# A change to a kernel

A Trainium2 kernel in raw Bass. Each change is traced through the code before it is run; then its result is given, and at the end why.

## The inputs

From the reference program:

~~~python
D_MODEL = 1024
BATCH = 1
SEQ = 2048
DEPTH = 1
DEC_BATCH = 8
DEC_SEQ = 8
PAST_LEN = 8192
PAGE_SIZE = 128
MIX_WIDTH = D_MODEL
ATT_WIDTH = MIX_WIDTH // 2
HEAD_DIM = 64
N_HEADS = ATT_WIDTH // HEAD_DIM
POOL_WIDTH = MIX_WIDTH - ATT_WIDTH
POOL_WINDOWS = (2, 4, 8, 16)
N_POOL_GROUPS = len(POOL_WINDOWS)
POOL_GROUP_DIM = POOL_WIDTH // N_POOL_GROUPS
MAX_WINDOW = max(POOL_WINDOWS)
IN_WIDTH = 3 * ATT_WIDTH + N_HEADS + POOL_WIDTH
D_FF = ((8 * D_MODEL // 3 + 127) // 128) * 128
CONV_WIDTH = 3
Q_BLOCK = 128
LN_EPS = 1e-5
ATTN_SCALE = HEAD_DIM ** -0.5
ALPHA = (2 * DEPTH) ** 0.25
BETA = (8 * DEPTH) ** -0.25
FORGET_BIAS_MIN = 3.0
FORGET_BIAS_MAX = 10.0
FORGET_W_SCALE = 0.1
NEG_INF = -1e30
kernel_name = "hymba_fox_pool_convffn_step"
~~~

The reference program's inputs, by name, type and shape:

~~~text
x_prompt: float32 [1, 2048, 1024]
x_sample: float32 [8, 8, 1024]
cache_k: float32 [1, 640, 128, 8, 64]
cache_v: float32 [1, 640, 128, 8, 64]
cache_logf: float32 [1, 640, 128, 8]
state_pool: float32 [1, 8, 15, 512]
state_conv: float32 [1, 8, 2, 5632]
page_table: int32 [8, 64]
w_in: float32 [1, 1024, 2056]
b_f: float32 [1, 8]
w_pool: float32 [1, 4, 128, 128]
pool_scale: float32 [1, 512]
w_out: float32 [1, 1024, 1024]
ln1_g: float32 [1, 1024]
ln1_b: float32 [1, 1024]
w_up: float32 [1, 1024, 5632]
b_up: float32 [1, 5632]
w_conv: float32 [1, 3, 5632]
b_conv: float32 [1, 5632]
w_down: float32 [1, 2816, 1024]
ln2_g: float32 [1, 1024]
ln2_b: float32 [1, 1024]
~~~

## The kernel

This version passes the check below. Parts that the changes do not touch are left out, as marked.

~~~python
from contextlib import ExitStack
import numpy as np
import concourse.bass as bass
from concourse import mybir
F32 = mybir.dt.float32
BF16 = mybir.dt.bfloat16
F32R = mybir.dt.float32r
I32 = mybir.dt.int32
ALU = mybir.AluOpType
ACT = mybir.ActivationFunctionType
AXX = mybir.AxisListType.X
P = 128
D = 1024
DC = D // P
SEQ = 2048
NB, NT = 8, 8
S = NB * NT
H, HD = 8, 64
AW = H * HD
AC = AW // P
# ... lines 21 to 26 left out
FC = FF // P
PAGE = 128
NPG = 64
# ... lines 30 to 36 left out
TB = 512
# ... lines 38 to 43 left out
    def sb(self, name, shape, dt=F32):
        return self.ctx.enter_context(self.nc.sbuf_tensor(f"{self.tag}_{name}", shape, dt))
    def ps(self, name, shape, dt=F32):
        return self.ctx.enter_context(self.nc.psum_tensor(f"{self.tag}_ps_{name}", shape, dt))
    def sem(self, name):
        self.sems.append(self.nc.alloc_semaphore(name=f"{self.tag}_{name}"))
        return self.sems[-1]
# ... lines 51 to 56 left out
        self.eng, self.sem, self.base, self.n = eng, sem, 0, 0
# ... lines 58 to 63 left out
def stage_project(nc, io, sc, persist):
# ... lines 65 to 80 left out
    with ExitStack() as ctx:
# ... lines 82 to 88 left out
        qk = early[:, 0:2048].rearrange("p (a c t) -> p a c t", a=4, c=AC)
# ... lines 90 to 97 left out
        latep, ids, after = m.sb("latep", [P, P]), m.sb("ids", [P, 4], I32), m.sb("after", [P, H])
        ps_x = m.ps("x", [P, 2, 512])
        ps_p = m.ps("p", [P, BANKS, 512])
        ps_t = m.ps("t", [P, 3, 512])
# ... lines 102 to 125 left out
        def _(sp):
# ... lines 127 to 151 left out
            for t in range(TILES):
                row, rows = prow[:, t % 2, :], slice(t * P, (t + 1) * P)
# ... lines 154 to 412 left out
        def _(pool):
# ... lines 414 to 421 left out
            for t in range(TILES):
# ... lines 423 to 425 left out
                row = prow[:, t % 2, :]
# ... lines 427 to 445 left out
def load_head(sp, sc, persist, h):
    qs, ks, q2, k2, head_in = (persist[n] for n in ("qs", "ks", "q2", "k2", "head_in"))
    par, c, rows = h % 2, h // 2, slice((h % 2) * HD, (h % 2 + 1) * HD)
# ... lines 449 to 455 left out
def stage_gates_pool(nc, io, sc, persist):
    with ExitStack() as ctx:
# ... lines 458 to 465 left out
        before = m.sb("before", [P, P])
# ... lines 467 to 487 left out
        ps_s = m.ps("s", [P, 512])
# ... lines 489 to 656 left out
def stage_attention(nc, io, sc, persist):
# ... lines 658 to 662 left out
    PIECE, HALF = 512, 1024
    PBUF = 4
    PAIRS, NAT_AFTER = NTR // 2, 2
    SBANKS, TBANKS = 3, 4
    EARLY, EXP_AFTER = 3, 2
# ... lines 668 to 672 left out
    def halves(n, r):
# ... lines 674 to 688 left out
    for n in range(NGR - 1):
        coming, last_step = parts_of(n + 1), steps[n] - 1
        columns = [pieces(n + 1, r)[j][1] for r, j in coming]
        made = 0
        for (r, j), w in zip(coming, columns):
            at = min(last_step, made * max(1, steps[n] - EARLY) // sum(columns))
# ... lines 695 to 725 left out
    with ExitStack() as ctx:
# ... lines 727 to 730 left out
        row = m.sb("row", [P, 2, 4, SEQ])
        p_hi, p_lo = m.sb("p_hi", [P, PBUF, 512], F32R), m.sb("p_lo", [P, PBUF, 512], F32R)
        oT = persist["raw"][0][:, :].rearrange("p (a d) -> p a d", a=2)
        both = m.sb("both", [P, HD])
        least, lowest = m.sb("least", [P, 4, 4, 4]), m.sb("lowest", [P, 4, 4])
        total, rec = m.sb("total", [P, 4, 4, 2]), m.sb("rec", [P, 4, 4])
        ps_s = m.ps("s", [P, SBANKS, PIECE])
        ps_t = m.ps("t", [P, TBANKS, 512])
        ps_o = m.ps("o", [P, 512])
        v_in = [m.sem("v_in0"), m.sem("v_in1")]
        c_in, logf_out = m.sem("c_in"), m.sem("logf_out")
        s_done, s_copied, least_ready, exp_done = m.sem("s_done"), m.sem("s_copied"), m.sem("least_ready"), m.sem("exp_done")
        t_done, hi_done, t_free, pv_done = m.sem("t_done"), m.sem("hi_done"), m.sem("t_free"), m.sem("pv_done")
# ... lines 744 to 766 left out
        def _(pe):
            def logits(n, r, j):
# ... lines 769 to 797 left out
            def times_v(i):
                n, k = turns[i]
                h, o = groups[n][0], skip(i) * P
                pe.wait_ge(t_free, tick_of[i] + 1)
                if n % 4 == 0 and k == 0:
                    pe.wait_ge(v_in[h % 2], 16 * (h // 2 + 1))
                if k == 0 and n:
                    pe.wait_ge(o_copied, n)
                nc.tensor.matmul(ps_o[:, o:512], v[:, h % 2, k, :], p_hi[:, i % PBUF, o:512], start=k == 0, stop=False,
                                 skip_group_check=True)
                nc.tensor.matmul(ps_o[:, o:512], v[:, h % 2, k, :], p_lo[:, i % PBUF, o:512], start=False,
                                 stop=k == steps[n] - 1, skip_group_check=True).then_inc(pv_done, 1)
# ... lines 810 to 834 left out
        def _(dve):
# ... lines 836 to 849 left out
            def rest(i):
                o = skip(i) * P
                dve.wait_ge(hi_done, i + 1)
                if i >= PBUF:
                    dve.wait_ge(pv_done, i - PBUF + 1)
                nc.vector.tensor_tensor(p_lo[:, i % PBUF, o:512], ps_t[:, tick_of[i] % TBANKS, o:512],
                                        p_hi[:, i % PBUF, o:512].bitcast(F32), ALU.subtract).then_inc(t_free, 1)
            def normalise(n):
                h, g = groups[n]
                dve.wait_ge(exp_done, exps_until(n, 1))
                if len(halves(n, 3)) > 1:
                    nc.vector.tensor_tensor(total[:, n % 4, :, 0], total[:, n % 4, :, 0], total[:, n % 4, :, 1], ALU.add)\
                        .then_inc(summed, 1)
                    dve.wait_ge(summed, sum(len(halves(k, 3)) > 1 for k in range(n + 1)))
# ... lines 864 to 885 left out
        def _(act):
            def exp(n, r, j):
                o, w = halves(n, r)[j]
                act.wait_ge(s_copied, copied(n, r))
                bias = least[:, n % 4, r, 0:1]
                if len(pieces(n, r)) > 1:
                    act.wait_ge(least_ready, many_of[n, r])
                    bias = lowest[:, n % 4, r:r + 1]
                if n >= 4:
                    act.wait_ge(rec_ready, n - 3)
                nc.scalar.activation(row[:, n % 2, r, o:o + w], row[:, n % 2, r, o:o + w], ACT.Exp, bias=bias, scale=-1.0,
                                     accum_out=total[:, n % 4, r, j:j + 1]).then_inc(exp_done, 1)
            def high(i):
                o = skip(i) * P
                act.wait_ge(t_done, i + 1)
                if i >= PBUF:
                    act.wait_ge(pv_done, i - PBUF + 1)
                nc.scalar.copy(p_hi[:, i % PBUF, o:512], ps_t[:, tick_of[i] % TBANKS, o:512]).then_inc(hi_done, 1)
            def o_out(n):
                act.wait_ge(pv_done, first_t[n + 1])
                if n >= 2:
                    act.wait_ge(nat_done, n - 1)
                nc.scalar.copy(oT[:, n % 2, :], ps_o[:, :]).then_inc(o_copied, 1)
# ... lines 909 to 920 left out
class Norm:
    def __init__(self, nc, m, gain, shift):
        self.nc, self.gain, self.shift = nc, gain, shift
# ... lines 924 to 927 left out
        self.rows_in, self.gained = m.sem("rows_in"), m.sem("gained")
    STEPS = 7
    def vector(self, dve, link, r, n, k, rows):
# ... lines 931 to 937 left out
        nc.vector.tensor_scalar(var, mv[0:rows, k, 1:2], EPS, None, ALU.add).then_inc(self.var_ready, 1)
# ... lines 939 to 944 left out
        dve.wait_ge(self.rows_in, 32)
        link(nc.vector.scalar_tensor_tensor(r, r, mv[0:rows, k, 0:1], self.gain[0:rows, :], ALU.subtract, ALU.mult))
        nc.vector.scalar_tensor_tensor(r, r, inv, self.shift[0:rows, :], ALU.mult, ALU.add).then_inc(self.gained, 1)
# ... lines 948 to 953 left out
def stage_mix_prompt(nc, io, sc, persist):
# ... lines 955 to 957 left out
    with ExitStack() as ctx:
# ... lines 959 to 965 left out
        gain, shift = m.sb("gain", [P, D]), m.sb("shift", [P, D])
        norm = Norm(nc, m, gain, shift)
# ... lines 968 to 990 left out
        def _(sp):
# ... lines 992 to 1007 left out
            sp.dma_start(gain[:, :], io["ln1_g"].partition_broadcast(P).rearrange("p a d -> p (a d)")).then_inc(norm.rows_in, 16)
            sp.dma_start(shift[:, :], io["ln1_b"].partition_broadcast(P).rearrange("p a d -> p (a d)")).then_inc(norm.rows_in, 16)
# ... lines 1010 to 1014 left out
        def _(pe):
# ... lines 1016 to 1021 left out
            def normed_transposes(t):
                pe.wait_ge(norm.gained, t + 1)
# ... lines 1024 to 1105 left out
        def _(dve):
# ... lines 1107 to 1124 left out
            for t in range(TILES):
                par = t % 2
                row = r[:, par, :]
# ... lines 1128 to 1151 left out
class BlockNorm:
    def __init__(self, nc, m, n, gain, shift, stats, mv, inv):
        self.nc, self.n, self.gain, self.shift, self.stats, self.mv, self.inv = nc, n, gain, shift, stats, mv, inv
        self.var, self.root, self.t1 = (m.sb(x, [P, n]) for x in ("var", "root", "t1"))
        self.measured, self.var_ready, self.root_ready = m.sem("measured"), m.sem("var_ready"), m.sem("root_ready")
        self.rows_in, self.gained = m.sem("rows_in"), m.sem("gained")
        self.chain = m.sem("norm_chain")
    def moments(self, row, w, k):
        self.nc.vector.bn_stats(self.stats[:, k, w, :], row).then_inc(self.measured, 1)
# ... lines 1161 to 1171 left out
    def invert(self, dve, link, b):
# ... lines 1173 to 1175 left out
        link(nc.vector.reciprocal(inv, root))
        link(nc.vector.tensor_tensor(t1, inv, inv, ALU.mult))
# ... lines 1178 to 1186 stand in the diff
        link(last)
        for w, row in enumerate(halves):
            last = nc.vector.scalar_tensor_tensor(row, row, self.inv[:, k:k + 1], self.shift[:, w * 512:(w + 1) * 512],
                                                  ALU.mult, ALU.add)
        last.then_inc(self.gained, 1)
def stage_ffn_decode(nc, io, sc, persist):
    N, TPB, RAW, UN, PARTS = TB, TB // P, 3, NPG // 4, NPG // 4 + 1
    KR, GR = 3, 3
    SWEEPS = D // 512
    UPH, DOWNH = 4 * FC, SWEEPS * FC
    LATE = FC - TPB
# ... lines 1198 to 1201 left out
    NK = NB * UN
    def where(q):
# ... lines 1204 to 1206 left out
        return b, i, (i - UPH + (i - UPH) // FC * LATE) % FC, None, (i - UPH) // FC
    def is_up(q):
        return q % HB < UPH
# ... lines 1210 to 1221 stand in the diff
            for x in ((1, 2, 3, 4) if s < NB else (1, 2)):
                at[q] = ("X", s, x)
                q += 1
        assert q <= NQ, (q, NQ)
        return at
    step_at = decode_places()
    def part(s, u):
        return PARTS * s + 1 + u
# ... lines 1230 to 1236 stand in the diff
        raw = persist["raw"] + [m.sb("raw2", [P, D])]
        w_hi, w_lo = m.sb("w_hi", [P, 4, 512], F32R), m.sb("w_lo", [P, 4, 512], F32R)
# ... lines 1239 to 1246 left out
        rows = [r[:, :, :], g[:, LATE:FC, :]]
        hist = m.sb("hist", [P, FC, 2, 2])
# ... lines 1249 to 1270 stand in the diff
        hi_done, lo_done, w_used = m.sem("hi_done"), m.sem("lo_done"), m.sem("w_used")
        x_hi_done, x_lo_done = m.sem("x_hi_done"), m.sem("x_lo_done")
        up_out, halos, tails, tap0, taps = m.sem("up_out"), m.sem("halos"), m.sem("tails"), m.sem("tap0"), m.sem("taps")
        gelu_done, prod_done, chain = m.sem("gelu_done"), m.sem("prod_done"), m.sem("chain")
        g_hi_done, g_lo_done = m.sem("g_hi_done"), m.sem("g_lo_done")
        y_done, r_late_in = m.sem("y_done"), m.sem("r_late_in")
        y_read, stored, hist_ready, state_out = m.sem("y_read"), m.sem("stored"), m.sem("hist_ready"), m.sem("state_out")
        k_in = [m.sem(f"k_in{i}") for i in range(KR)]
# ... lines 1279 to 1281 left out
        k_turned, s_done, s_copied, exp_done = m.sem("k_turned"), m.sem("s_done"), m.sem("s_copied"), m.sem("exp_done")
        t_done, t_copied, pv_done = m.sem("t_done"), m.sem("t_copied"), m.sem("pv_done")
# ... lines 1284 to 1299 left out
        MOMENTS_AT, ROOT_AT, SCALE_AT = (1, 3), 5, (7, 9, 11, 13)
# ... lines 1301 to 1310 left out
        def _(sp):
# ... lines 1312 to 1324 left out
            def load_x(b, k):
                if k == 0:
                    sp.wait_ge(w_used, HB * (b - 1) + UPH)
                sp.dma_start(x_lo[:, :, k * P:(k + 1) * P].bitcast(F32), sc["x1T"][TPB * b + k]).then_inc(x_in, 16)
            def load_r(b, w):
                src = sc["x1"][TB * b:TB * (b + 1), w * 512:(w + 1) * 512].rearrange("(t p) c -> p t c", p=P)
                if w == 0:
                    sp.wait_ge(stored, 16 * 2 * TPB * b)
                    sp.dma_start(rows[0], src).then_inc(r_in, 16)
                else:
                    sp.wait_ge(g_lo_done, SWEEPS * FC * b + FC + TPB)
                    sp.dma_start(rows[1], src).then_inc(r_late_in, 16)
            sp.dma_start(ids[:, :], io["page_ids"]).then_inc(ids_in, 16)
            load_w(2)
# ... lines 1339 to 1348 stand in the diff
                    sp.wait_ge(w_used, HB * b + UPH)
                    sp.dma_start(rs, io["x_sample"].rearrange("b t d -> (b t) d")).then_inc(mix_in, 16)
                    sp.dma_start(pool_s, sc["poolT"][TILES, :, :, 0:S]).then_inc(mix_in, 16)
                    for row, name in ((gain1, "ln1_g"), (shift1, "ln1_b")):
                        sp.dma_start(row, io[name].partition_broadcast(S).rearrange("p a d -> p (a d)")).then_inc(mix_in, 16)
                    sp.wait_ge(s_copied, NK)
# ... lines 1355 to 1357 left out
                if not is_up(q):
                    if down(q) in X_LOAD_AT and b + 1 < BLOCKS:
                        load_x(b + 1, X_LOAD_AT.index(down(q)))
# ... lines 1361 to 1363 left out
                        load_r(b, 1)
            def load_sample(n):
# ... lines 1366 to 1371 stand in the diff
            for n in range(2, 7):
                load_sample(n)
            sp.wait_ge(lo_done, NQ)
            load_sample(7)
            sp.wait_ge(g_lo_done, SWEEPS * FC * BLOCKS)
# ... lines 1377 to 1381 left out
            sp.wait_ge(stored, 16 * 2 * TPB * (BLOCKS - 1))
        @block.tensor
        def _(pe):
# ... lines 1385 to 1400 left out
            def down_half(q, b, k):
                pos, G, (hi, lo) = k % FC, SWEEPS * b + k // FC, g_split(k)
                pe.wait_ge(lo_done, q + 1)
                pe.wait_ge(g_lo_done, SWEEPS * FC * b + k + 1)
                for i in range(TPB):
                    if pos == 0 and G:
                        pe.wait_ge(y_read, TPB * (G - 1) + i + 1)
# ... lines 1408 to 1410 left out
                    if pos == FC - 1 and i + 1 < TPB:
                        last.then_inc(y_done, 1)
                last.then_inc(w_used, 1)
# ... lines 1414 to 1438 stand in the diff
                n = UN * s + u
                pe.wait_ge(t_copied, part(s, u) + 1)
                pe.wait_ge(v_in[n % 2], 64 * (n // 2 + 1))
# ... lines 1442 to 1448 stand in the diff
            def between(s, x):
                if x == 1:
                    if s:
                        pe.wait_ge(lp_ready, s)
                        for st in range(2):
                            last = nc.tensor.matmul(ps_t[:, 2 * P:2 * P + 1], lsel[:, st, :], lp[:, st:st + 1],
                                                    start=st == 0, stop=st == 1)
                        last.then_inc(sum_pe, 1)
                    if s < NB:
                        pe.wait_ge(top_ready, s + 1)
                        pe.wait_ge(t_copied, PARTS * s)
                        nc.tensor.transpose(ps_t[0:2, 0:P], mx[:, :], ident[:, :]).then_inc(top_pe, 1)
                if x == 2:
# ... lines 1462 to 1469 left out
                    if s < NB:
                        nc.tensor.transpose(ps_t[:, P:2 * P], mxe[:, :], ident[:, :]).then_inc(mxe_pe, 1)
# ... lines 1472 to 1477 left out
                if x == 4:
                    pe.wait_ge(t_copied, PARTS * s + 1)
# ... lines 1480 to 1484 left out
                    last.then_inc(pv_done, 1)
            def mix_sample():
# ... lines 1487 to 1490 left out
                for c in range(0, DC, 2):
                    for hf in range(2):
                        for k in (c, c + 1):
                            out = ps_u[k % 2 * S:(k % 2 + 1) * S, hf, :]
                            rows_in = attT_s[:, k, :] if k < AC else pool_s[:, k - AC, :]
# ... lines 1496 to 1498 left out
            for q in range(NQ):
# ... lines 1500 to 1509 left out
                if q in step_at:
                    kind, s, u = step_at[q]
                    if kind == "T":
# ... lines 1513 to 1522 stand in the diff
            pe.wait_ge(osb_ready, NB)
            for c in range(DC):
                last = nc.tensor.transpose(ps_d[:, c * S:(c + 1) * S], rs[:, c * P:(c + 1) * P], ident[0:S, 0:S])
            last.then_inc(xs_turned, 1)
        @block.scalar
        def _(act):
# ... lines 1529 to 1535 left out
            def round_x(b, c):
                if c == 0:
                    act.wait_ge(x_in, 16 * TPB * b)
# ... lines 1539 to 1568 left out
            def exp(s, u):
                act.wait_ge(s_copied, UN * (s + 1))
                act.wait_ge(nbias_ready, s + 1)
                act.wait_ge(t_done, part(s, u))
                for st in range(2):
                    last = nc.scalar.activation(ecur[:, st, :].rearrange("p (t j) -> p j t", j=4),
                                                logits[:, st, u * P:(u + 1) * P].rearrange("p (j t) -> p j t", j=4), ACT.Exp,
                                                bias=nbias[:, st:st + 1], scale=SCALE, accum_out=sums[:, st, u + 1:u + 2])
                last.then_inc(exp_done, 1)
# ... lines 1578 to 1590 left out
            for q in range(NQ):
# ... lines 1592 to 1596 left out
                if not is_up(q):
                    if down(q) + 2 < SWEEPS * FC:
                        round_g(b, down(q) + 2)
                    if down(q) in X_SPLIT_AT and b + 1 < BLOCKS:
                        round_x(b + 1, 2 * X_SPLIT_AT.index(down(q)))
                elif hf == 1:
                    up_done(q, b, f, gv)
                if b and i == ROOT_AT:
# ... lines 1605 to 1612 stand in the diff
                        exp(s, 0)
                if q == ROW_AT[0]:
                    act.wait_ge(mix_used, DC // 2)
                    nc.scalar.copy(odd_sum, ps_u[S:2 * S, :, :].rearrange("p a c -> p (a c)")).then_inc(odd_ready, 1)
                if q == ROW_AT[1]:
                    act.wait_ge(var_s_ready, 1)
                    nc.scalar.activation(norm.root[0:S, 0:1], norm.var[0:S, 0:1], ACT.Sqrt).then_inc(root_s_ready, 1)
# ... lines 1620 to 1622 left out
        def _(dve):
            links, norm_links = Link(dve, chain), Link(dve, norm.chain)
# ... lines 1625 to 1633 left out
            def rest_of_g(b, k):
                dve.wait_ge(g_hi_done, SWEEPS * FC * b + k + 1)
                hi, lo = g_split(k)
                nc.vector.tensor_tensor(lo, g[:, chunk(k), :], hi.bitcast(F32), ALU.subtract).then_inc(g_lo_done, 1)
# ... lines 1638 to 1644 left out
            def gate(b, f):
                nf = FC * b + f
                dve.wait_ge(gelu_done, nf + 1)
# ... lines 1648 to 1653 stand in the diff
            def residual(q, b, w):
                if w == 0:
# ... lines 1656 to 1658 left out
                for i in range(TPB):
                    if i + 1 < TPB:
                        dve.wait_ge(y_done, (TPB - 1) * (SWEEPS * b + w) + i + 1)
                    else:
                        dve.wait_ge(w_used, q + 1)
                    row = rows[w][:, i, :]
                    nc.vector.scalar_tensor_tensor(row, row, ALPHA, ps_y[:, i, :], ALU.mult, ALU.add).then_inc(y_read, 1)
# ... lines 1666 to 1684 stand in the diff
                    dve.wait_ge(exp_done, PARTS * s)
                    if s >= 2:
                        dve.wait_ge(sum_pe, s - 1)
                    nc.vector.reduce_sum(lp[:, :], sums[:, :, :], AXX).then_inc(lp_ready, 1)
                if s < NB:
# ... lines 1690 to 1692 left out
                    nc.vector.tensor_copy(logits[:, :, NPG * 32:], snew[:, s, :, :]).then_inc(new_copied, 1)
                    nc.vector.reduce_max(tops[:, :, 0], snew[:, s, :, :], AXX).then_inc(unit_top, 1)
                    dve.wait_ge(unit_top, s + 1)
                    dve.wait_ge(s_copied, UN * (s + 1))
                    dve.wait_ge(new_copied, s + 1)
                    nc.vector.reduce_max(mx[:, :], tops[:, :, :], AXX).then_inc(top_ready, 1)
# ... lines 1699 to 1711 stand in the diff
            def between(s, x):
                if x == 1:
                    if s < NB:
                        dve.wait_ge(top_pe, s + 1)
                    if s:
                        dve.wait_ge(sum_pe, s)
                        nc.vector.reciprocal(rec[:, :], ps_t[:, 2 * P:2 * P + 1]).then_inc(rec_ready, 1)
                        dve.wait_ge(rec_ready, s)
                        dve.wait_ge(pv_done, PARTS * s)
                        if s >= 2:
                            dve.wait_ge(turned_pe, s - 1)
                        nc.vector.tensor_scalar(osb[:, :], ps_o, rec[:, 0:1], None, ALU.mult).then_inc(osb_ready, 1)
                    if s < NB:
                        nc.vector.reduce_max(mxb[:, :].rearrange("s (h q) -> s h q", h=4),
                                             ps_t[0:2, 0:P].rearrange("s (h b q) -> s h q b", h=4, b=4), AXX).then_inc(mxb_ready, 1)
# ... lines 1727 to 1732 left out
                if x == 2:
                    if s < NB:
                        dve.wait_ge(mxe_pe, s + 1)
                    if s:
                        dve.wait_ge(turned_pe, s)
                        for hh in range(2):
                            half = slice(64 * hh, 64 * hh + 64)
# ... lines 1740 to 1743 left out
                    if s < NB:
                        if s:
                            dve.wait_ge(exp_done, PARTS * s)
                        nc.vector.tensor_scalar(nbias[:, :], ps_t[:, P:P + 2], -SCALE, None, ALU.mult).then_inc(nbias_ready, 1)
                if x == 3:
                    dve.wait_ge(t_done, PARTS * s + 1)
                    if s:
                        dve.wait_ge(pv_done, PARTS * (s - 1) + 1)
                    nc.vector.reduce_sum(ptn[:, :, :].rearrange("k s (h q) -> k s h q", h=4),
                                         ps_t[0:32, 0:2 * P].rearrange("k (s h b q) -> k s h q b", s=2, h=4, b=4), AXX)\
                        .then_inc(t_copied, 1)
            nc.vector.memset(mxe[:, :], 0.0).then_inc(cleared, 1)
            dve.wait_ge(cleared, 1)
# ... lines 1757 to 1762 stand in the diff
                    low(q + 3)
                if i in (UPH - 4, UPH - 2):
# ... lines 1765 to 1781 left out
                if b and i in MOMENTS_AT:
                    first = 2 * MOMENTS_AT.index(i)
                    measure(b - 1, 1, first)
                    measure(b - 1, 1, first + 1)
                    if first + 2 == TPB:
                        norm.variance(dve, norm_links, b - 1)
# ... lines 1788 to 1807 stand in the diff
                if q == ROW_AT[0]:
                    dve.wait_ge(mix_in, 64)
# ... lines 1810 to 1813 left out
                    norm_links(last)
                    dve.wait_ge(odd_ready, 1)
                    norm_links(nc.vector.tensor_tensor(rs, rs, odd_sum, ALU.add))
                if q == ROW_AT[1]:
# ... lines 1818 to 1821 left out
                    nc.vector.tensor_scalar(norm.var[0:S, 0:1], mv_s[0:S, 1:2], EPS, None, ALU.add).then_inc(var_s_ready, 1)
# ... lines 1823 to 1833 left out
        def _(pool):
            def load_k(half):
                s, first = half // (2 * UN), 2 * half
                _, pages = nc.values_load_multi_w_load_instructions(
                    ids[0:1, first:first + 2], engines=(mybir.EngineType.Pool,), min_val=0, max_val=NPOOL - 1)
                if half >= KR:
                    pool.wait_ge(k_turned, half - KR + 1)
                for j in range(2):
                    pool.dma_start(kin[:, half % KR, j, :], io["cache_k"][ds(pages[j], 1), :, :].rearrange("a t c -> (a t) c"))\
                        .then_inc(k_in[half % KR], 16)
            def load_bias(n):
                s, u = n // UN, n % UN
                if n >= 2:
                    pool.wait_ge(s_copied, n - 1)
                page = s % 2 * NPG + 4 * u
                for st in range(2):
                    terms = sc["wT"][s // 2, 16 * st:16 * st + 16, page:page + 4, :].rearrange("r p k -> r (p k)")
                    pool.dma_start(forget[:, n % 2, st, :], terms.unsqueeze(1).to_broadcast([16, NT, P]))\
                        .then_inc(forget_in[n % 2], 16)
# ... lines 1853 to 1856 left out
            def spread_q(s):
                if s:
                    pool.wait_ge(s_done, UN * s)
# ... lines 1860 to 1862 left out
                for b in range(4):
                    part = slice(b * 32, (b + 1) * 32)
                    last = nc.gpsimd.tensor_copy(qbd[part, :, b * NT:(b + 1) * NT], qs[part, :, :])
                last.then_inc(q_ready, 1)
            def load_vnew(s):
                if s:
                    pool.wait_ge(pv_done, PARTS * (s - 1) + 1)
                pool.dma_start(vnew[:, :], io["v_sample"][32 * (s // 4):32 * (s // 4) + 32, :]).then_inc(vn_in, 16)
            def load_v(n):
                _, pages = nc.values_load_multi_w_load_instructions(
                    ids[0:1, 4 * n:4 * n + 4], engines=(mybir.EngineType.Pool,), min_val=0, max_val=NPOOL - 1)
                if n >= 2:
                    pool.wait_ge(pv_done, part((n - 2) // UN, (n - 2) % UN) + 1)
                for j in range(4):
                    pool.dma_start(vin[j:P:4, n % 2, :, :],
                                   io["cache_v"][ds(pages[j], 1), :, :].rearrange("a (b t) c -> (a t) b c", b=4))\
                        .then_inc(v_in[n % 2], 16)
            def finish(b, k):
                n = TPB * b + k
                pool.wait_ge(norm.gained, n + 1)
                for w in range(SWEEPS):
                    pool.dma_start(io["y_prompt"][n * P:(n + 1) * P, w * 512:(w + 1) * 512], rows[w][:, k, :]).then_inc(stored, 16)
            nc.gpsimd.memset(hist[:, :, :, :], 0.0).then_inc(hist_ready, 1)
            load_q(0)
            nc.gpsimd.memset(qbd[:, :, :], 0.0).then_inc(q_zero, 1)
            pool.wait_ge(ids_in, 16)
            load_k(0)
            load_k(1)
            spread_q(0)
            load_bias(0)
            load_bias(1)
            load_vnew(0)
# ... lines 1895 to 1900 stand in the diff
                    finish(q // HB - 1, SCALE_AT.index(i))
# ... lines 1902 to 1924 stand in the diff
    N, T, RAW, CV, UNIT = S, NT, 16, 4, 2048
    PAIRS, QUADS = FC // 2, (FC // 2 + 1) // 2
# ... lines 1927 to 1931 left out
    with ExitStack() as ctx:
        m = Mem(nc, ctx, "S")
        ident, r, x_all = persist["ident"], persist["rs"][:, :], persist["xs_all"]
        gain2, shift2 = persist["gain2"], persist["shift2"]
        rows = [persist["r_first"], persist["g"][:, FC - TB // P:FC, :]]
# ... lines 1937 to 1950 left out
        var_ready, root_ready, gained = m.sem("var_ready"), m.sem("root_ready"), m.sem("gained")
# ... lines 1952 to 1960 left out
        def _(pool):
            for k in range(TB // P):
                t = TILES - TB // P + k
                pool.wait_ge(rows_done, k + 1)
                for w in range(2):
                    pool.dma_start(io["y_prompt"][t * P:(t + 1) * P, w * 512:(w + 1) * 512], rows[w][:, k, :]).then_inc(y_out, 16)
            pool.wait_ge(y_out, 16 * 2 * (TB // P))
        @block.sync
        def _(sp):
# ... lines 1970 to 1986 left out
            sp.wait_ge(gained, 1)
# ... lines 1988 to 2030 left out
        def _(act):
# ... lines 2032 to 2037 left out
            def add_bias(quad):
                act.wait_ge(turned, quad + 1)
                for j in pairs_of(quad):
                    for i in range(2):
                        for gv in range(2):
                            at, f = (2 * i + gv) * P + j % 2 * N, 2 * j + i
# ... lines 2044 to 2078 left out
            nc.scalar.copy(hist, h[:, :, :, :, T:T + 2]).then_inc(tails, 1)
# ... lines 2080 to 2084 left out
        def _(dve):
# ... lines 2086 to 2125 left out
            link(nc.vector.reciprocal(all_inv, block_root))
            link(nc.vector.tensor_tensor(block_t, all_inv, all_inv, ALU.mult))
# ... lines 2128 to 2133 stand in the diff
            dve.wait_ge(halos, 1)
            for quad in range(1, QUADS + 2):
# ... lines 2136 to 2161 left out
            nc.vector.scalar_tensor_tensor(r, r, inv[0:N, :], shift2[0:N, :], ALU.mult, ALU.add).then_inc(gained, 1)
def constants():
# ... lines 2164 to 2175 left out
    hs, b, q = r // 32, r // 8 % 4, r % 8
# ... lines 2177 to 2195 left out
def build(nc, io, sc):
    with ExitStack() as outer:
        m = Mem(nc, outer, "all")
        masks = m.sb("masks", [P, P])
        persist = {"ident": m.sb("ident", [P, P]), "identb": masks[:, 0:P // 2].bitcast(BF16),
                   "causal": masks[:, P // 2:P].bitcast(BF16), "q_seq": masks[:, :].rearrange("p (f q) -> p f q", q=NT)}
# ... lines 2202 to 2217 left out
        with ExitStack() as kept:
# ... lines 2219 to 2238 left out
            persist["odd_sum"] = over_x("odd_sum", 3584, [S, D])
            persist["gain1"], persist["shift1"] = over_x("gain1", 1024, [S, D]), over_x("shift1", 2048, [S, D])
            persist["pool_s"] = over_x("pool_s", 3072, [P, G, S])
            persist["xs_all"], persist["rs"] = over_x("xs_all", 4608, [P, DC, S]), over_x("rs", 5120, [S, D])
            persist["gs"] = over_x("gs", 0, [P, FC, S])
            persist["s_coef"], persist["s_small"] = over_x("s_coef", 2816, [P, FC, 2, 5]), over_x("s_small", 3048, [P, 32])
            nm = Mem(nc, kept, "N")
# ... lines 2246 to 2253 stand in the diff
            def over_g(name, at, shape):
                return nc.alloc_sbuf_tensor_at("N_" + name, shape, F32, offset=g_at + 4 * at)
            def over_dec(name, at, shape):
                return nc.alloc_sbuf_tensor_at("N_" + name, shape, F32, offset=dec_at + 4 * at)
            persist["lent"] = [over_x("lent0", 0, [P, D]), over_x("lent1", 6144, [P, D]), over_x("lent2", 7168, [P, D])]
            persist["lent"] += [over_dec(f"lent{3 + k}", k * D, [P, D]) for k in range(5)]
# ... lines 2260 to 2265 stand in the diff
            stage_sample(nc, io, sc, persist)
OUTPUTS = {"y_prompt": (SEQ, D), "y_sample": (S, D), "k_prompt": (SEQ, AW), "v_prompt": (SEQ, AW),
           "logf_prompt": (SEQ, H), "pool_prompt": (MAXW - 1, PW), "conv_prompt": (P, FC, 2, 2),
           "k_sample": (S, AW), "v_sample": (S, AW), "logf_sample": (S, H),
           "pool_sample": (NB, MAXW - 1, PW), "conv_sample": (P, FC, 2, NB, 2)}
SCRATCH = {"qk": (4, AC, P, SEQ), "v": (H, P, TILES, P), "wfold": (G, P, D), "q_s": (S, AW), "aug": (H, 4, SEQ),
           "poolT": (TILES + 1, P, G, P), "x1": (SEQ, D), "x1T": (TILES, P, DC, P),
# ... lines 2273 to 2289 left out
    io = {name: nc.dram_tensor(name, x.shape, mybir.dt.from_np(x.dtype), kind="ExternalInput").ap()
          for name, x in arrays.items()}
# ... lines 2292 to 2303 left out
~~~

## The check

Each version is built for the chip and then run in the instruction-level simulator with its race detector on. The run must end, and the outputs must be finite and agree with the reference within bounds. A version can fail by a data race, a semaphore race, a deadlock, NaN or inf, wrong values, a read of memory that it has not written, or a refusal by the build. The simulator fills memory that was never written with NaN and refuses most reads of bytes that still belong to an earlier tile.

## Change 1, to the kernel above

~~~diff
--- before.py
+++ after.py
@@ -1178,9 +1178,9 @@
         link(nc.vector.tensor_tensor(t1, t1, var, ALU.mult))
         link(nc.vector.tensor_scalar(t1, t1, -0.5, 1.5, ALU.mult, ALU.add))
         link(nc.vector.tensor_tensor(inv, inv, t1, ALU.mult))
-    def scale_rows(self, dve, link, halves, k):
+    def scale_rows(self, dve, link, halves, b, k):
         nc = self.nc
-        dve.wait_ge(self.rows_in, 32)
+        dve.wait_ge(self.rows_in, 32 * (b + 1))
         for w, row in enumerate(halves):
             last = nc.vector.scalar_tensor_tensor(row, row, self.mv[:, k, 0:1], self.gain[:, w * 512:(w + 1) * 512],
                                                   ALU.subtract, ALU.mult)
@@ -1210,12 +1210,18 @@
     def decode_places():
         at, q = {}, 6
         for s in range(NB + 1):
-            names = ("Q", "R") if s == 0 else ("T", "E", "QV") if s < NB else ("T", "V")
-            for u in range(UN):
+            if s == 0:
+                names = (("Q", 0, 0), ("R", 0, 0), ("K", 0, 0), None)
+            elif s < NB:
+                names = (("T", -1, 0), ("E", -1, 0), ("T", -1, 1), ("E", -1, 1), ("QV", 0, 0), ("K", 0, 0))
+            else:
+                names = (("T", -1, 0), ("E", -1, 0), ("T", -1, 1), ("V", -1, 0))
+            for u in range(0, UN, 2):
                 if 0 < s and is_up(q):
                     q += -(q % HB) % 4
-                for name in names:
-                    at[q] = (name, s if name in ("Q", "R", "QV") else s - 1, u)
+                for entry in names:
+                    if entry:
+                        at[q] = (entry[0], s + entry[1], u + entry[2])
                     q += 1
             if is_up(q):
                 q += -(q % HB) % 4
@@ -1230,7 +1236,8 @@
     with ExitStack() as ctx:
         m = Mem(nc, ctx, "F")
         ident, snew, attT_s = persist["ident"], persist["snew"], persist["attT_s"]
-        gain, shift = persist["gain2"], persist["shift2"]
+        GAIN = LATE - 4
+        gain, shift = (persist["g"][:, f:f + 2, :].rearrange("p f t -> p (f t)") for f in (GAIN, GAIN + 2))
         norm = BlockNorm(nc, m, TPB, gain, shift, persist["stats"], persist["mv"], persist["inv"])
         x_hi, x_lo = persist["x_hi"], persist["x_lo"]
         r = persist["r_first"]
@@ -1249,22 +1256,22 @@
         ps_u = m.ps("u", [P, 2, 512])
         ps_y = m.ps("y", [P, TPB, 512])
         kin = persist["dec"][:, 0:3072].rearrange("p (k j c) -> p k j c", k=KR, j=2)
-        kt = persist["dec"][:, 3072:5120].rearrange("p (a b) -> p a b", a=16)
+        kt = [persist["dec"][:, 3072:5120].rearrange("p (a b) -> p a b", a=16), persist["dec"][:, 13376:15424].rearrange("p (a b) -> p a b", a=16)]
         vin = persist["dec"][:, 5120:9216].rearrange("p (a b c) -> p a b c", a=2, b=4)
-        vnew = m.sb("vnew", [32, AW])
+        vnew_ids = m.sb("vnew_ids", [P, AW])
+        vnew, ids = vnew_ids[0:32, :], vnew_ids[64:65, 0:NB * NPG].bitcast(I32)
         qs, qbd, forget = persist["q_seq"], m.sb("qbd", [P, 16, 32]), m.sb("forget", [P, 2, 2, P])
         logits = persist["dec"][:, 9216:13376].rearrange("p (a k) -> p a k", a=2)
         ecur, enew = m.sb("ecur", [P, 2, P]), persist["enew"]
-        pt, ptn = m.sb("pt", [P, 2, 4, 32]), m.sb("ptn", [32, 2, 32])
+        pt, ptn = m.sb("pt", [P, 2, 2, 4, 32]), m.sb("ptn", [32, 2, 32])
         nbias, sums, tops = m.sb("nbias", [P, 2]), persist["sums"], m.sb("tops", [P, 2, PARTS])
         mx, mxb, mxe = m.sb("mx", [P, 2]), m.sb("mxb", [2, 32]), m.sb("mxe", [P, P])
         lp, rec, osb = m.sb("lp", [P, 2]), m.sb("rec", [P, 1]), m.sb("osb", [P, 2 * P])
         lsel, osel = m.sb("lsel", [P, 2, P]), m.sb("osel", [P, AC, 16])
-        ids = m.sb("ids", [1, NB * NPG], I32)
         stats_s, mv_s = (ecur[:, 0, 0:12].rearrange("p (a b) -> p a b", a=2), ecur[:, 0, 12:14])
         ps_d = m.ps("d", [P, 512])
         ps_t = m.ps("t", [P, 512])
-        ps_s, ps_o = ps_t[:, 2 * P:4 * P], ps_d[:, 0:2 * P]
+        ps_s, ps_o = [ps_t[:, 2 * P:4 * P], ps_t[:, 0:2 * P]], ps_d[:, 0:2 * P]
         coef_in, x_in, r_in, cin, ids_in = (
             m.sem(n) for n in ("coef_in", "x_in", "r_in", "cin", "ids_in"))
         raw_in = persist["raw_in"] + [m.sem("raw_in2")]
@@ -1339,10 +1346,12 @@
             sp.dma_start(coef[:, :, :, :], io["coef_t"]).then_inc(coef_in, 16)
             for dst, name in ((lsel[:, :, :], "c_lsel"), (osel[:, :, :], "c_osel")):
                 sp.dma_start(dst, io[name]).then_inc(cin, 16)
-            sp.dma_start(gain[:, :], io["ln2_g"].partition_broadcast(P).rearrange("p a d -> p (a d)")).then_inc(norm.rows_in, 16)
-            sp.dma_start(shift[:, :], io["ln2_b"].partition_broadcast(P).rearrange("p a d -> p (a d)")).then_inc(norm.rows_in, 16)
             for q in range(NQ):
                 b, i, f, gv, hf = where(q)
+                if b and i == 0:
+                    sp.wait_ge(g_lo_done, SWEEPS * FC * b)
+                    for row, name in ((gain, "ln2_g"), (shift, "ln2_b")):
+                        sp.dma_start(row, io[name].partition_broadcast(P).rearrange("p a d -> p (a d)")).then_inc(norm.rows_in, 16)
                 if q % 2 == 1 and q // 2 + RAW < NQ // 2:
                     load_w(q // 2 + RAW)
                 if b == BLOCKS - 1 and not is_up(q) and down(q) == MIX_LOAD_AT:
@@ -1366,6 +1375,8 @@
                 sp.dma_start(persist["s_raw"][n // 2][:, n % 2, :], io["w_up_t"][n].rearrange("p g c k -> p (g c k)"))\
                     .then_inc(persist["s_raw_in"][n], 16)
             sp.wait_ge(att_out, NB)
+            for row, name in ((persist["gain2"], "ln2_g"), (persist["shift2"], "ln2_b")):
+                sp.dma_start(row[:, :], io[name].partition_broadcast(P).rearrange("p a d -> p (a d)")).then_inc(persist["gain2_in"], 16)
             load_sample(0)
             load_sample(1)
             sp.wait_ge(mix_used, DC // 2)
@@ -1414,25 +1425,25 @@
             def turn_p(s, u):
                 pe.wait_ge(exp_done, part(s, u) + 1)
                 pe.wait_ge(t_copied, part(s, u))
-                pe.wait_ge(s_copied, min(UN * (s + 1) + u, NK))
+                pe.wait_ge(s_copied, min(UN * (s + 1) + u - u % 2, NK))
                 for st in range(2):
                     last = nc.tensor.transpose(ps_t[:, st * P:(st + 1) * P], ecur[:, st, :], ident[:, :])
                 last.then_inc(t_done, 1)
             def qk(s, u):
                 n = UN * s + u
                 pe.wait_ge(k_turned, 2 * n + 2)
-                if n:
-                    pe.wait_ge(s_copied, n)
+                if n >= 2:
+                    pe.wait_ge(s_copied, n - 1)
                 if s:
                     pe.wait_ge(t_copied, part(s - 1, u) + 1)
                 if u == 0:
                     pe.wait_ge(q_ready, s + 1)
                 for st in range(2):
-                    out = ps_s[:, st * P:(st + 1) * P]
+                    out = ps_s[n % 2][:, st * P:(st + 1) * P]
                     for half in range(2):
                         for hs in range(4):
                             f = 2 * (4 * st + hs) + half
-                            last = nc.tensor.matmul(out[32 * hs:32 * hs + 32, :], qbd[:, f, :], kt[:, f, :],
+                            last = nc.tensor.matmul(out[32 * hs:32 * hs + 32, :], qbd[:, f, :], kt[n % 2][:, f, :],
                                                     start=half == 0, stop=half == 1, skip_group_check=True)
                 last.then_inc(s_done, 1)
             def times_v(s, u):
@@ -1442,7 +1453,7 @@
                 for b in range(4):
                     for st in range(2):
                         row = 64 * st + 32 * (b % 2)
-                        last = nc.tensor.matmul(ps_o[row:row + 32, :], pt[:, st, b, :],
+                        last = nc.tensor.matmul(ps_o[row:row + 32, :], pt[:, u % 2, st, b, :],
                                                 vin[:, n % 2, b, st * 2 * P:(st + 1) * 2 * P], start=u == 0 and b == 1,
                                                 stop=False, skip_group_check=True)
                 last.then_inc(pv_done, 1)
@@ -1513,10 +1524,13 @@
                         turn_p(s, u)
                     if kind in ("Q", "QV"):
                         qk(s, u)
+                        qk(s, u + 1)
                     if kind == "QV":
                         times_v(s - 1, u)
+                        times_v(s - 1, u + 1)
                     if kind == "V":
                         times_v(s, u)
+                        times_v(s, u + 1)
                     if kind == "X":
                         between(s, u)
             pe.wait_ge(rs_gained, 1)
@@ -1605,8 +1619,10 @@
                     norm.take_root(act, b - 1)
                 if q in step_at:
                     kind, s, u = step_at[q]
-                    if kind == ("E" if s < NB - 1 else "V") and u + 1 < UN:
+                    if kind == "E" and u + 1 < UN:
                         exp(s, u + 1)
+                    if kind == "V" and u + 2 < UN:
+                        exp(s, u + 2)
                     if kind == "X" and u == 2 and s < NB:
                         exp_new(s)
                     if kind == "X" and u == 3:
@@ -1648,6 +1664,8 @@
                 dve.wait_ge(taps, 2 * nf + 2)
                 if b:
                     dve.wait_ge(g_lo_done, SWEEPS * FC * b)
+                    if f == GAIN:
+                        dve.wait_ge(norm.gained, TPB * b)
                     if f == LATE:
                         dve.wait_ge(stored, 16 * 2 * TPB * b)
                 nc.vector.tensor_tensor(g[:, f, :], cv[:, 0, :], cv[:, 1, :], ALU.mult).then_inc(prod_done, 1)
@@ -1666,19 +1684,19 @@
             def measure(b, w, k):
                 dve.wait_ge(y_read, TPB * (SWEEPS * b + w) + k + 1)
                 norm.moments(rows[w][:, k, :], w, k)
-            def scale_rows(k):
-                norm.scale_rows(dve, norm_links, [x[:, k, :] for x in rows], k)
+            def scale_rows(b, k):
+                norm.scale_rows(dve, norm_links, [x[:, k, :] for x in rows], b, k)
             def turn_k(n):
                 for half in (2 * n, 2 * n + 1):
                     dve.wait_ge(k_in[half % KR], 32 * (half // KR + 1))
-                    if n:
-                        dve.wait_ge(s_done, n)
-                    nc.vector.transpose(kt[:, :, half % 2 * 64:(half % 2 + 1) * 64].rearrange("p f (j t) -> p j f t", j=2),
+                    if n >= 2:
+                        dve.wait_ge(s_done, n - 1)
+                    nc.vector.transpose(kt[n % 2][:, :, half % 2 * 64:(half % 2 + 1) * 64].rearrange("p f (j t) -> p j f t", j=2),
                                         kin[:, half % KR, :, :].rearrange("p j (f t) -> p j f t", t=32)).then_inc(k_turned, 1)
             def copy_pt(s, u):
                 dve.wait_ge(t_done, part(s, u) + 1)
-                dve.wait_ge(pv_done, part(s, u))
-                nc.vector.tensor_copy(pt[:, :, :, :].rearrange("p s b (h q) -> p s h b q", h=4),
+                dve.wait_ge(pv_done, part(s, u - u % 2))
+                nc.vector.tensor_copy(pt[:, u % 2, :, :, :].rearrange("p s b (h q) -> p s h b q", h=4),
                                       ps_t[:, 0:2 * P].rearrange("p (s h b q) -> p s h b q", s=2, h=4, b=4)).then_inc(t_copied, 1)
             def ends(s):
                 if s:
@@ -1699,13 +1717,13 @@
             def add_forget(s, u):
                 n = UN * s + u
                 dve.wait_ge(forget_in[n % 2], 32 * (n // 2 + 1))
-                dve.wait_ge(s_done, n + 1)
+                dve.wait_ge(s_done, n - n % 2 + 2)
                 if s:
                     dve.wait_ge(top_ready, s)
                     dve.wait_ge(exp_done, part(s - 1, u) + 1)
                 for st in range(2):
                     last = nc.vector.tensor_tensor_reduce(
-                        logits[:, st, u * P:(u + 1) * P], ps_s[:, st * P:(st + 1) * P],
+                        logits[:, st, u * P:(u + 1) * P], ps_s[n % 2][:, st * P:(st + 1) * P],
                         forget[:, n % 2, st, :], 1.0, LEAST, ALU.add, ALU.max,
                         accum_out=tops[:, st, u + 1:u + 2])
                 last.then_inc(s_copied, 1)
@@ -1757,6 +1775,7 @@
             for q in range(3):
                 low(q)
             turn_k(0)
+            turn_k(1)
             for q in range(NQ):
                 b, i, f, gv, hf = where(q)
                 if q + 3 < NQ:
@@ -1788,20 +1807,21 @@
                 if b and i in SCALE_AT:
                     if i == SCALE_AT[0]:
                         norm.invert(dve, norm_links, b - 1)
-                    scale_rows(SCALE_AT.index(i))
+                    scale_rows(b - 1, SCALE_AT.index(i))
                 if q in step_at:
                     kind, s, u = step_at[q]
                     if kind == "T":
                         copy_pt(s, u)
                     if kind in ("R", "QV"):
                         add_forget(s, u)
-                        if u < UN - 1:
-                            turn_k(UN * s + u + 1)
-                        if u == UN - 1:
+                        add_forget(s, u + 1)
+                        if u == UN - 2:
                             ends(s)
-                            if s + 1 < NB:
-                                turn_k(UN * s + u + 1)
-                    if kind == "V" and u == UN - 1:
+                        if UN * s + u + 2 < NK:
+                            turn_k(UN * s + u + 2)
+                    if kind == "K" and UN * s + u + 3 < NK:
+                        turn_k(UN * s + u + 3)
+                    if kind == "V" and u == UN - 2:
                         ends(NB)
                     if kind == "X":
                         between(s, u)
@@ -1895,6 +1915,8 @@
             load_k(2)
             for n in range(2):
                 load_v(n)
+            for half in range(KR, KR + 4):
+                load_k(half)
             for q in range(NQ):
                 i = q % HB
                 if q >= HB and i in SCALE_AT:
@@ -1902,23 +1924,26 @@
                 if q in step_at:
                     kind, s, u = step_at[q]
                     n = UN * s + u
-                    if kind == "Q":
-                        load_k(2 * n + 3)
-                        load_k(2 * n + 4)
-                    if kind == "T":
-                        coming = n + UN
-                        for half in (2 * coming + 3, 2 * coming + 4):
+                    if kind in ("QV", "V"):
+                        done = n - UN if kind == "QV" else n
+                        for v in (done + 2, done + 3):
+                            if v < NK:
+                                load_v(v)
+                    if kind in ("Q", "QV"):
+                        for coming in (n + 2, n + 3):
+                            if coming < NK:
+                                load_bias(coming)
+                        for half in (2 * n + 7, 2 * n + 8):
                             if half < 2 * NK:
                                 load_k(half)
-                        if n and n + 1 < NK:
-                            load_v(n + 1)
-                    if kind in ("Q", "QV"):
-                        if n + 2 < NK:
-                            load_bias(n + 2)
                         if u == UN // 2 and s + 1 < NB:
                             load_q(s + 1)
-                        if u == UN - 1 and s + 1 < NB:
+                        if u == UN - 2 and s + 1 < NB:
                             spread_q(s + 1)
+                    if kind == "K":
+                        for half in (2 * n + 9, 2 * n + 10):
+                            if half < 2 * NK:
+                                load_k(half)
                     if kind == "X" and u == 4 and s + 1 < NB:
                         load_vnew(s + 1)
 def stage_sample(nc, io, sc, persist):
@@ -2128,6 +2153,7 @@
             link(nc.vector.tensor_tensor(block_t, block_t, block_var, ALU.mult))
             link(nc.vector.tensor_scalar(block_t, block_t, -0.5, 1.5, ALU.mult, ALU.add))
             link(nc.vector.tensor_tensor(all_inv, all_inv, block_t, ALU.mult))
+            dve.wait_ge(persist["gain2_in"], 32)
             for k in range(TB // P):
                 finish_rows(k)
             dve.wait_ge(c_in, 16)
@@ -2246,8 +2272,7 @@
             g_at = nc.sbuf_base
             persist["g"] = nm.sb("g", [P, FC, TB])
             dec_at = nc.sbuf_base
-            persist["dec"] = nm.sb("dec", [P, 13376])
-            persist["gain2"], persist["shift2"] = nm.sb("gain2", [P, D]), nm.sb("shift2", [P, D])
+            persist["dec"] = nm.sb("dec", [P, 15424])
             persist["r_first"] = nm.sb("r", [P, TB // P, 512])
             persist["stats"] = nm.sb("stats", [P, TB // P, 2, 6])
             persist["mv"], persist["inv"] = nm.sb("mv", [P, TB // P, 2]), nm.sb("inv", [P, TB // P])
@@ -2260,6 +2285,8 @@
             persist["s_raw"] = [over_dec("s_raw0", 8192, [P, 2, 2048]), over_dec("s_raw1", 4096, [P, 2, 2048]),
                                 over_dec("s_raw2", 0, [P, 2, 2048]), over_x("s_raw3", 6144, [P, 2, 2048]),
                                 over_g("s_raw4", 0, [P, 2, 2048]), over_g("s_raw5", 4096, [P, 2, 2048])]
+            persist["gain2"], persist["shift2"] = over_dec("gain2", 12288, [P, D]), over_dec("shift2", 13312, [P, D])
+            persist["gain2_in"] = nm.sem("gain2_in")
             persist["s_cv"] = over_g("s_cv", 8192, [P, 4, 2, 2, S])
             persist["s_raw_in"] = [nm.sem(f"s_raw_in{i}") for i in range(12)]
             stage_ffn_decode(nc, io, sc, persist)
~~~

### Trace

1. Hunks, in order.
- `scale_rows` gains `b` and waits `rows_in` for 32*(b+1).
- `decode_places` moves to pairs of units, with new kinds "K" and None.
- `gain`, `shift` become views of `g` at chunks GAIN=LATE-4 to LATE-1.
- `kt` becomes two buffers, `dec` 3072:5120 and 13376:15424. `vnew` and `ids` share `vnew_ids`. `pt` is doubled. `ps_s` is a list: `ps_t` upper half and `ps_t` lower half.
- SP reloads gain and shift at i==0 of each block b>0, and loads `gain2`/`shift2` after `att_out`.
- PE `turn_p`, `qk`, `times_v`, and the step calls; ACT `exp` placement; DVE `gate`, `turn_k`, `copy_pt`, `add_forget`, and the step calls; Pool loads.
- `stage_sample` waits `gain2_in`. `build` enlarges `dec`, moves `gain2`/`shift2` over `dec`, adds a semaphore.

2. Space. `dec` grows 2048 words, 8192 B. `pt` grows 256 words, 1024 B. Two [P,1024] gains leave, 8192 B. `vnew` was 512 words and `ids` 512 words, each reserved on all partitions; together now 512 words, so 2048 B are saved. Net: +8192+1024-8192-2048 = -1024 B. It fits.

3. Operand legality of `ids`. `ids[0:1, first:first+2]` feeds register loads; the view starts at partition 64, one row. NB*NPG = 512 columns of F32 bitcast to I32, same size. `vnew` is partitions 0 to 31. The DMA `ids[:, :]` has shape [1,512]. `vnew` as a matmul operand still starts at partition 0. A register load reads one element at an address, and partition 64 is a quadrant start. `vnew_ids[0:32, :]` gives an AP, and `vnew[:, :]` on it is valid. Bytes are disjoint by partition.

4. `ps_s[n % 2]`. FF = ((8192//3+127)//128)*128: 2730+127=2857, //128=22, so 2816 and FC=22. UPH=88, SWEEPS=2, DOWNH=44, HB=132 if it is their sum. LATE=22-4=18, GAIN=14. Chunks 14 to 17 hold gain (14,15) and shift (16,17), 1024 words each, matching `w*512` slices.

5. `ps_t` has one 2 KiB bank. Its halves: columns 0:256 for odd units, which transposes in `turn_p` also use; 256:512 for even units. Does `qk(s,u+1)` into 0:256 meet `turn_p` results? `qk` for odd u waits `t_copied >= part(s-1,u)+1`, which is that unit's own copy-out, so the transpose of (s-1,u) has been read. For u+1 odd: part(s-1,u+1)+1 covers both transposes of the pair. For the even one the wait is part(s-1,u)+1, and the write goes to 256:512. Fine for columns; but the bank is shared, and the DVE may be reading the bank while PE writes.

6. Collision within QV. PE does qk(s,u), qk(s,u+1), back to back. DVE between: `copy_pt(s-1,u+1)` reads `ps_t[:, 0:256]`. It is in step "T" of u+1. PE's qk(s,u) waits `t_copied >= part(s-1,u)+1`, only the copy of u, not of u+1. So is qk(s,u), in the same bank, ordered after `copy_pt(s-1,u+1)`? On PE the order is T(u), E, T(u+1), E, QV. PE issues `turn_p(s-1,u+1)` and then, two weight steps on, `qk(s,u)`. What sits between: the weight matmuls of the E step and of the QV step. Does another wait reach? `k_turned >= 2n+2`: `turn_k` of n was done earlier, in QV or K of the previous pair, so it does not bind. `s_copied >= n-1`: earlier as well. `q_ready` is for u==0 only.

7. Weight matmuls between T(u+1) at step q and QV at q+2. They use `lo_done >= q'+1` (printed in `down_half`: `pe.wait_ge(lo_done, q + 1)`). The DVE calls `low(q + 3)` at the top of its loop trip q. So PE's half q+2 waits `lo_done >= q+3`, done by `low(q+2)`, issued in DVE trip q-1, before the `copy_pt` of trip q. Thus PE at step q+2 can run with DVE still in trip q. Is the half run before or after the step in PE's trip? Lines 1500 to 1509 precede `if q in step_at`, so the half of q+2 runs first. That gives no order to trip q's `copy_pt`. Another edge, PE's use of `ps_u` and `up_out`, runs from ACT; for up halves the copy-out is partly left out.

8. Did the old version have the same gap? There qk(s,u) waited `t_copied >= part(s-1,u)+1` with u the only live transpose, exactly covering the last PE write in that bank. Now the wait of the first qk of a pair covers u and not u+1. The question is whether a chain closes it by another route. For qk(s,u), u even, s>=1: `times_v` comes after both. `turn_p(s-1,u+1)` waits `t_copied >= part(s-1,u+1)`, i.e. PARTS*(s-1)+2+u, equal to part(s-1,u)+1. So none of these waits ahead of qk(s,u) is for the copy of u+1.

9. Is it a true conflict? `copy_pt` reads all 128 partitions of `ps_t`, columns 0:256; qk(s,u) writes columns 256:512, all four quadrants, same bank. The Trainium skill's PSUM page says a TensorE write and a VectorE read of one bank and quadrant at once collide even at disjoint columns. Whether the checker counts it per bank depends on its model, though the question lists bank conflicts among races. Does old code run such overlaps? Old `add_forget(s,u)` read 256:512 while `turn_p(s,u')` wrote 0:256: `turn_p` waits `s_copied >= min(UN*(s+1)+u, NK)`, a wait that exists solely for bank exclusion. That shows the passing code guards by bank.

10. `turn_p` now: `s_copied >= UN*(s+1)+u-u%2`; for T(s-1,u+1) during sample s, it means units up to UN*s+u are copied, all earlier pairs. Good. `add_forget` waits `s_done >= n-n%2+2`, both qk done: bank guard again. So the author guards reads of `ps_s` by both writes, yet the T/QV edge is the odd one.

11. The `has_written` side: qk with start clears bits across the bank, but transposes do not accumulate; qk(s,u+1) starts after qk(s,u) is complete in issue order. Each `hs` group targets a different quadrant; start at half==0 clears, half==1 adds at once. Fine.

12. Remaining places. `pt`: `copy_pt` waits `pv_done >= part(s,u-u%2)`, covering the earlier pair, two buffers. For u=0, part(s,0)=PARTS*s+1 includes the new part. Good. `times_v` for both units follows `t_copied`. Note `times_v(s-1,u+1)` does wait for u+1's copy, but after the qk pair.

13. `kt`: `turn_k(n)` waits `s_done >= n-1`, so unit n-2 is consumed. QV calls `turn_k(n+2)` after `add_forget`, K calls n+3. Starting pair (0,1) is in the prologue, and `load_k` 0 to 6 precede; `load_k(3)` waits `k_turned` 1. Halves per Q: 2n+7, 2n+8; K: 2n+9, 2n+10. n=0 gives 7 to 10, n=2 gives 11 to 14: no gap. `turn_k(2)` uses halves 4,5; `turn_k(3)` uses 6,7, loaded by Q. No cycle.

14. `load_v` at QV: n-UN+2, +3 wait `pv_done` of the present pair. Trip: v 0,1 in the prologue, then 2,3; last V pair gives 128 and is dropped. T(s,u+1) for PE does not wait for v. `load_bias` n+2, n+3 waits `s_copied` n+1, n+2; the previous pair was already loaded. ACT `exp(s,u)` waits `t_done >= part(s,u)`. At V, `exp(s,u+2)` has its `turn_p(u+1)` already issued; at E of u=1, exp(2): before QV; `add_forget` waits exp_done for u+1. Good.

15. gain/shift: SP waits `g_lo_done >= 44*b`, so all of g of block b-1 is consumed; scaling uses 32*b; `gate` waits `norm.gained >= 4*b` at f==GAIN. SCALE_AT 7 to 13 precedes f=14 (i=56). The SP reload at i==0 precedes `load_w` of later halves: W loads run ahead three pairs, so the w for q up to 132b+5 is loaded already; SP blocks until PE... `g_lo_done` needs only block b-1 work. No cycle. `gain2` over `dec` 12288 to 14335 covers logits and `kt[1]`; `att_out` NB follows all of these. The last block's rows use all of `persist["gain2"]` after 32. Good.

16. Ranking. Deadlock, values and space close. The remaining open place is step 6: qk(s,u) against `copy_pt(s-1,u+1)` in the one `ps_t` bank, two halves of weight work apart, with no printed semaphore between them. The left-out lines of the up half may add a wait, for instance on `lo_done` as in `down_half`, which step 7 shows is not enough. The forecast is a data race, a PSUM bank conflict, with the risk that an unseen edge keeps the two ordered.

Verdict before the run: it fails with a data race (chance of passing: 42 in 100).

### Result

The version failed with a data race.

~~~text
PsumBankConflict: PSUM bank conflict (core 0): PE WRITE(F_ps_t) and the earlier DVE READ(F_ps_t) both use PSUM bank 7, partitions 0-31, and nothing orders them: the earlier instruction is DVE instruction #1638 and engine PE is only synchronized with DVE instructions through #1634.
Prior Instruction I-31418 : DVE TensorCopy wait:S[F_pv_done]>=1 out=[dt.float32@F_pt_set+256:[[512, 128], [128, 2], [8, 4], [32, 4], [1, 8]]] in=[dt.float32@F_ps_t_set:[[512, 128], [1, 256]]]  update:S[F_t_copied]++1
Current Instruction I-16059 :  PE Matmult wait:S[F_q_ready]>=2 out=[dt.float32@F_ps_t_set+256:[[512, 32], [1, 128]]] in=[dt.float32@N_dec_set+3072:[[15424, 128], [1, 128]], dt.float32@F_qbd_set:[[512, 128], [1, 32]]] start_tensor_calc=True stop_tensor_calc=False tile_size=(128, 32) tile_position=(0, 0) 
~~~

## Trying a fix

Step 6 found it. PE is the first Matmult of `qk(1, 0)`: `q_ready` >= 2, even buffer `F_ps_t_set+256`. DVE #1638 is `copy_pt(0, 1)`: `pv_done` >= 1, output `F_pt_set+256`. The wait `part(s - 1, u) + 1` needs the pair's odd copy too.

~~~diff
--- before.py
+++ after.py
@@ -1436,5 +1436,5 @@
                     pe.wait_ge(s_copied, n - 1)
                 if s:
-                    pe.wait_ge(t_copied, part(s - 1, u) + 1)
+                    pe.wait_ge(t_copied, part(s - 1, u - u % 2 + 1) + 1)
                 if u == 0:
                     pe.wait_ge(q_ready, s + 1)
~~~

Both products of a pair now wait for its odd copy, the last read of the transposes. That copy itself waits for `turn_p` and an earlier `pv_done`, and nothing ahead of it on the DVE waits for this pair's `qk`, so no cycle arises. In sample 0 the wait `k_turned >= 2 * n + 2` already puts an even `qk` behind both earlier `add_forget` reads. Space and counts are unchanged. The risk is a later fault, such as one in the reloaded gains or the moved `gain2`, that this stop hid. Chance of passing: 77 in 100.

The patched version passed the check.

The run confirms that naming the odd copy clears the conflict and that no further fault hid behind it; the patched version was not run on a chip. The patch cures the fault. It gives up only the overlap of the even `qk` with that copy, since for odd `u` the count is unchanged. The try's `k_turned` argument for sample 0 holds in the printed code.

## Why change 1 failed

The deciding rule is that a PSUM bank is open to one engine at a time per quadrant, whatever the columns. It stands in the message and in the Trainium skill's PSUM page. In the kernel before the change each QV followed its own T, so the same wait named the last copy. That page reports `PSUM_COLLISION` and wrong reads at disjoint columns, so a chip would be harmed whenever the two overlap; not run.

The trace in hindsight. Steps 6 to 8 decided it, and the cause named is the reported one.

Step 9 is unsupported in "the question lists bank conflicts among races": the check as printed names a data race and a semaphore race only, and it is the message that shows bank conflicts count. Its old pair also has the wrong sample: `turn_p(s, u')` runs beside `add_forget` of sample s+1, as the `UN*(s+1)` of its wait shows.

Step 10 is false in "it means units up to UN*s+u are copied": a count of `UN*s+u` ends at unit `UN*s+u-1`; the conclusion on earlier pairs holds. Step 13 is false in "`turn_k(3)` uses 6,7, loaded by Q": half 6 comes from the prologue loop `range(KR, KR + 4)`, and only 7 from Q.

Step 7 took the placement of the weight half before the step, and its `lo_done` wait for up halves, from left-out lines; step 16's open doubt about an extra wait there is settled by the message, which shows none sufficient. Step 3's register load from partition 64 rested on a guess; the patched version keeps it and passes.

To carry over. When steps that share a PSUM bank and quadrant are regrouped, recount each wait against the last access by the other engine that the new order puts before it, even where the columns are disjoint.
